# A change to a kernel

A Trainium2 kernel in raw Bass. Each change is traced through the code before it is run; then its result is given, and at the end why.

## The inputs

From the reference program:

~~~python
D_MODEL = 1024
BATCH = 1
SEQ = 256
DEPTH = 2
HEAD_DIM = 64
A_HEADS = D_MODEL // (4 * HEAD_DIM)
A_VDIM = 2 * HEAD_DIM
B_HEADS = D_MODEL // (2 * HEAD_DIM)
C_HEADS = D_MODEL // HEAD_DIM
Q_BLOCK = 128
N_GROUPS = 4
EXPERTS_PER_GROUP = 4
N_EXPERTS = N_GROUPS * EXPERTS_PER_GROUP
TOP_K = 2
D_EXPERT = D_MODEL
MOE_BLOCK = 128
EPS = 1e-6
N_EVEN = (DEPTH + 1) // 2
N_ODD = DEPTH // 2
kernel_name = 'hybrid_diff_stickbreak_fox_hmoe'
_drawn_inputs = setup_inputs
def setup_inputs(seed: int = 0) -> dict:
    key = jax.random.key(seed)
    ks = iter(jax.random.split(key, 32))
    nrm = lambda shape, scale: jax.random.normal(next(ks), shape, jnp.float32) * scale
    gain = lambda shape: 1.0 + nrm(shape, 0.02)
    d = D_MODEL
    return {
        'x': nrm((BATCH, SEQ, d), 1.0),
        'norm_mix_g': gain((DEPTH, d)),
        'norm_ffn_g': gain((DEPTH, d)),
        'ab_w_in': nrm((N_EVEN, d, 3 * d), d ** -0.5),
        'a_q_gain': gain((N_EVEN, HEAD_DIM)),
        'a_k_gain': gain((N_EVEN, HEAD_DIM)),
        'a_lam_q1': nrm((N_EVEN, HEAD_DIM), 0.1),
        'a_lam_k1': nrm((N_EVEN, HEAD_DIM), 0.1),
        'a_lam_q2': nrm((N_EVEN, HEAD_DIM), 0.1),
        'a_lam_k2': nrm((N_EVEN, HEAD_DIM), 0.1),
        'a_subln_g': gain((N_EVEN, A_VDIM)),
        'ab_w_out': nrm((N_EVEN, d, d), d ** -0.5),
        'c_w_in': nrm((N_ODD, d, 3 * d + C_HEADS), d ** -0.5),
        'c_b_f': jax.random.uniform(next(ks), (N_ODD, C_HEADS), jnp.float32, 2.0, 5.0),
        'c_q_gain': gain((N_ODD, HEAD_DIM)),
        'c_k_gain': gain((N_ODD, HEAD_DIM)),
        'c_w_out': nrm((N_ODD, d, d), d ** -0.5),
        'moe_w_group': nrm((DEPTH, d, N_GROUPS), d ** -0.5),
        'moe_b_group': nrm((DEPTH, N_GROUPS), 0.01),
        'moe_w_router': nrm((DEPTH, d, N_EXPERTS), d ** -0.5),
        'moe_b_router': nrm((DEPTH, N_EXPERTS), 0.01),
        'moe_w_gate': nrm((DEPTH, N_EXPERTS, d, D_EXPERT), d ** -0.5),
        'moe_w_up': nrm((DEPTH, N_EXPERTS, d, D_EXPERT), d ** -0.5),
        'moe_w_down': nrm((DEPTH, N_EXPERTS, D_EXPERT, d), D_EXPERT ** -0.5),
    }
def setup_inputs(seed=0):
    import zlib
    import numpy as np
    out = dict(_drawn_inputs(seed))
    spreads = {}
    factors = {'a_lam_k2': 3.506,
     'c_q_gain': 8.0,
     'c_k_gain': 5.213,
     'moe_b_group': 4.358,
     'moe_b_router': 5.781}
    for name, (base, spread) in spreads.items():
        noise = np.random.default_rng([zlib.crc32(name.encode()), seed]).standard_normal(out[name].shape)
        drawn = base * np.exp(spread * noise) if base else spread * noise
        out[name] = __import__('jax').numpy.asarray(drawn.astype(out[name].dtype))
    for name, factor in factors.items():
        out[name] = (out[name] * factor).astype(out[name].dtype)
    return out
~~~

## The kernel

This version passes the check below. Parts that the changes do not touch are left out, as marked.

~~~python
import math
from contextlib import ExitStack
import concourse.bass as bass
from concourse import mybir
F32 = mybir.dt.float32
F32R = mybir.dt.float32r
BF16 = mybir.dt.bfloat16
I32 = mybir.dt.int32
ALU = mybir.AluOpType
ACT = mybir.ActivationFunctionType
AX_X = mybir.AxisListType.X
P = 128
D = 1024
T = 256
NT = T // P
NC = D // P
HALF = D // 2
SUB = NC // 2
COLS = 512
UNITS = 6
UNIT = SUB * D
HD = 64
A_HEADS, B_HEADS, C_HEADS = 4, 8, 16
JOBS = 8
# ... lines 25 to 35 stand in the diff
USES = [sum(1 for s, _ in PLACES if s == slot) for slot in range(RING + 1)]
SLOTS = 64
# ... lines 38 to 43 left out
STEPS = 2 * UNITS
SCALE = HD ** -0.5
ROOTS_EVEN = 5
EVEN_UNITS = [("norm", 0), ("norm", 4), ("v", 0), ("scaled", 8), ("plain", 12), ("v", HALF)]
ODD_UNITS = [("norm", 0), ("norm", 4), ("norm", 8), ("norm", 12), ("v", 0), ("v", HALF)]
PLAN = [EVEN_UNITS, ODD_UNITS]
class LayerSignals:
    def __init__(self, nc, ctx, layer, shared):
        def sem(name):
            return ctx.enter_context(nc.semaphore(f"{name}_{layer}"))
        self.rsq_in = shared["rsq_in"]
        self.rsq_guess = shared["rsq_guess"]
        self.hn_ready = shared["hn_ready"]
        self.w_high = shared["w_high"]
        self.w_low = shared["w_low"]
        self.out_psum = shared["out_psum"]
# ... lines 60 to 80 stand in the diff
        self.xt_psum = sem("xt_psum")
        self.xt_ready = sem("xt_ready")
# ... lines 83 to 91 left out
        self.y_high = sem("y_high")
        self.y_low = sem("y_low")
        self.scattered = sem("scattered")
        self.moe_out = sem("moe_out")
        self.unit_loaded = [sem(f"unit_loaded{u}") for u in range(RING + 1)]
        self.unit_used = [sem(f"unit_used{u}") for u in range(RING + 1)]
# ... lines 98 to 109 left out
def trunk(nc, x, norm_mix_g, norm_ffn_g, ab_w_in, a_q_gain, a_k_gain, a_lam_q1, a_lam_k1, a_lam_q2,
          a_lam_k2, a_subln_g, ab_w_out, c_w_in, c_b_f, c_q_gain, c_k_gain, c_w_out, moe_w_group,
          moe_b_group, moe_w_router, moe_b_router, moe_w_gate, moe_w_up, moe_w_down, out):
    with ExitStack() as ctx:
        def sb(name, shape, dt=F32):
            return ctx.enter_context(nc.sbuf_tensor(name, shape, dt))
        def sem(name):
# ... lines 117 to 126 stand in the diff
        hn_at = nc.sbuf_base - 4 * NT * D
# ... lines 128 to 138 stand in the diff
        qkT_at = nc.sbuf_base - 4 * 16 * T
        v_sb = sb("v_sb", [P, NT, D])
# ... lines 141 to 146 stand in the diff
        squares = [pT_flat[:, COLS * i:COLS * (i + 1)] for i in range(2)]
        probs_flat = probs.rearrange("p a b -> p (a b)")
# ... lines 149 to 159 left out
        bias_at = nc.sbuf_base - 2 * A_HEADS * SW
        def over_bias(name, n, at):
            return nc.alloc_sbuf_tensor_at(name, [96, n], BF16, offset=bias_at + at)
# ... lines 163 to 168 left out
        gain_mix = sb("gain_mix", [P, LAYERS, NC])
        gain_ffn = sb("gain_ffn", [P, LAYERS, NC])
# ... lines 171 to 176 left out
        wf3 = sb("wf3", [P, NC, 96])
        b_f = sb("b_f", [96, 1])
        w_rt = sb("w_rt", [P, LAYERS, NC, NR])
# ... lines 180 to 185 stand in the diff
        nmax = sb("nmax", [P, 2, 4])
        rsum = sb("rsum", [P, 2, 4])
        rinv = sb("rinv", [P, 2, 4])
        forget = [probs_flat[0:96, T * i:T * (i + 1)] for i in range(5)]
        root_parts = probs_flat[0:96, 5 * T:5 * T + T // 2].bitcast(BF16)
        cum = [over_bias(f"cum{i}", T, 2 * T * i) for i in range(3)]
# ... lines 192 to 199 stand in the diff
        picked = v_flat[:, 386:418].rearrange("p (t g e) -> p t g e", t=NT, g=N_GROUPS)
        beats = v_flat[:, 192:256].rearrange("p (k t e) -> p k t e", k=2, t=NT)
        weight_of = v_flat[:, 256:256 + NT * (ROUNDS * N_EXPERTS + 1)].rearrange("p (t e) -> p t e", t=NT)
        chosen_bf = sb("chosen_bf", [P, NT, N_EXPERTS], BF16)
        most = sb("most", [P, 2])
# ... lines 205 to 223 stand in the diff
        SUB_BANKS = [bank[7], bank[4]]
# ... lines 225 to 253 left out
        rows_low = sem("rows_low")
# ... lines 255 to 261 stand in the diff
        CONSTS = 20
# ... lines 263 to 267 left out
        SUBLN, SUB_AT = 4, JOBS - 2
# ... lines 269 to 273 left out
        def rows(w):
            return w.rearrange("(h p s) n -> h p s n", h=2, s=SUB)
        def whole(layer, u):
            return layer == 0 and u == 0
        def split(layer, u):
            return u if layer == 0 else UNITS - 1 + u + 1
# ... lines 280 to 286 stand in the diff
            return job + max(0, job - A_HEADS) if layer == 0 else 2 * job
# ... lines 288 to 290 left out
        def place(k, u):
            return PLACES[UNITS * k + u]
        def turns(octet, k):
            return octet * OCTET + k
        def used(s, octet, k, u):
            slot, lap = place(k, u)
            return s.unit_used[slot], octet * USES[slot] + (lap + 1)
        def spread_by(layer, j):
            groups, first = norm_steps[layer], max(norm_steps[layer] + 2, STEPS - norm_steps[layer])
            return max(0, -(-groups * (j - first + 1) // (STEPS - first)))
        def spread(column, shape):
            return column.to_broadcast(shape)
        def by_chunk(normed, t, h, s):
            return normed[:, t, HALF * h:HALF * (h + 1)].rearrange("p (q s) -> p s q", s=SUB)[:, s, :]
        def gains(table, layer, h, n):
            g = table[:, layer, SUB * h:SUB * (h + 1)]
# ... lines 307 to 313 left out
        def _(sp):
            for t in range(NT):
                sp.dma_start(x_sb[:, t, :], x[0, t * P:(t + 1) * P, :]).then_inc(x_loaded, 16)
            def load(dst, src, signal):
                sp.dma_start(dst, src).then_inc(signal, 16)
            def load_win(layer, u):
                for h in range(2):
                    sp.dma_start(win_view(u)[:, SUB * h:SUB * (h + 1), :],
                                 rows(w_in[layer])[h, :, :, COLS * u:COLS * (u + 1)]
                                 ).then_inc(layers[layer].unit_loaded[u], 16)
# ... lines 324 to 328 left out
            def load_unit(layer, slot, u, e):
                w = (moe_w_gate, moe_w_up, moe_w_down)[u // 2][layer]
                src = w[bass.ds(e, 1)].rearrange("e (h p s) n -> (e h) p (s n)", h=2, s=SUB)[u % 2]
                sp.dma_start(ring[slot][:, :], src).then_inc(layers[layer].unit_loaded[slot], 16)
# ... lines 333 to 349 left out
            for j, g in enumerate((a_lam_q1, a_lam_k1, a_lam_q2, a_lam_k2)):
                load(lam_in[:, j, :], g[0].partition_broadcast(P), params_loaded)
            for i in range(LAYERS):
                load(b_rt[:, i, 0:N_GROUPS], moe_b_group[i].partition_broadcast(P), router_loaded)
                load(b_rt[:, i, N_GROUPS:NR], moe_b_router[i].partition_broadcast(P), router_loaded)
                for w, c, n in ((moe_w_group, 0, N_GROUPS), (moe_w_router, N_GROUPS, N_EXPERTS)):
                    for h in range(2):
                        load(w_rt[:, i, SUB * h:SUB * (h + 1), c:c + n], rows(w[i])[h],
                             router_loaded)
            sp.wait_ge(forget_zeroed, 2)
            for g in range(3):
                load(b_f[32 * g:32 * g + C_HEADS, :], c_b_f[0].rearrange("(p a) -> p a", a=1),
                     forget_loaded)
                for h in range(2):
                    load(wf3[:, SUB * h:SUB * (h + 1), 32 * g:32 * g + C_HEADS],
                         rows(c_w_in[0])[h, :, :, 3 * D:3 * D + C_HEADS], forget_loaded)
# ... lines 366 to 377 stand in the diff
                sp.wait_ge(slots_ready, layer + 1)
                last_octet = sp.value_load(last_octets[0:1, layer:layer + 1],
                                          min_val=N_EXPERTS // OCTET - 1,
                                          max_val=ROUNDS * N_EXPERTS // OCTET - 1)
                with sp.Fori(0, last_octet) as octet:
                    first = (octet & (N_EXPERTS // OCTET - 1)) * OCTET
                    next_first = ((octet + 1) & (N_EXPERTS // OCTET - 1)) * OCTET
                    for i in [*range(RING + 1, OCTET_UNITS), *range(RING + 1)]:
                        slot, lap = PLACES[i]
                        k, u = i // UNITS, i % UNITS
                        if i > RING:
                            sp.wait_ge(s.unit_used[slot], octet * USES[slot] + lap)
                        else:
                            sp.wait_ge(s.unit_used[slot], octet * USES[slot] + USES[slot])
                        sp.nop(nofuse=True)
                        load_unit(layer, slot, u, (first if i > RING else next_first) + k)
                for i in range(RING + 1, OCTET_UNITS):
                    slot, lap = PLACES[i]
                    sp.wait_ge(s.unit_used[slot], last_octet * USES[slot] + lap)
                    load_unit(layer, slot, i % UNITS, N_EXPERTS - OCTET + i // UNITS)
                if layer + 1 < LAYERS:
                    for u in range(UNITS):
                        sp.wait_ge(s.unit_used[u], last_octet * USES[u] + USES[u])
                        load_win(layer + 1, u)
            for q in range(4):
                sp.wait_ge(layers[-1].moe_out, q + 1)
                t, h = q // 2, q % 2
                sp.dma_start(out[0, t * P:(t + 1) * P, HALF * h:HALF * (h + 1)],
                             x_sb[:, t, HALF * h:HALF * (h + 1)]).then_inc(out_stored, 16)
            sp.wait_ge(out_stored, 64)
        @block.gpsimd
        def _(pool):
# ... lines 410 to 452 left out
            for g in range(3):
                part = sel_head[32 * g:32 * (g + 1), :]
                last = select(part, part, [[-1, 32]], ALU.not_equal, 0, 1, 1.0)
# ... lines 456 to 459 left out
        def _(act):
# ... lines 461 to 465 left out
                act.wait_ge(act_step, steps[0])
# ... lines 467 to 476 stand in the diff
                                   ACT.Copy).then_inc(s.w_high, 1)
# ... lines 478 to 481 left out
                               ).then_inc(s.rsq_guess, 1)
# ... lines 483 to 489 stand in the diff
                s = layers[layer]
                banks = score_banks(layer, j)
                if is_b(layer, j):
# ... lines 493 to 502 stand in the diff
                    act.activation(z, z, ACT.Ln, bias=1.0).then_inc(s.b_ln, 1)
                    return
                for m in range(2):
                    slot = 2 * (j % 2) + m
# ... lines 507 to 510 left out
                    for i in range(NT):
                        k = 2 * m + i
                        last = act.activation(probs[:, slot, map_cols(i)], b[:, map_cols(i)], ACT.Exp,
                                              bias=nmax[:, j % 2, k:k + 1],
                                              accum_out=rsum[:, j % 2, k:k + 1])
                    last.then_inc(s.exp_done, 1)
            def second(layer, j):
                s = layers[layer]
                if is_b(layer, j):
                    slots_free(layer, j)
                    for m in range(2):
                        slot = 2 * (j % 2) + m
                        act.wait_ge(s.t_psum, maps_before(layer, j) + m + 1)
                        act.activation(probs[:, slot, :], score_banks(layer, j)[m][:, 0:SW], ACT.Exp
                                       ).then_inc(s.exp_done, 1)
# ... lines 526 to 539 stand in the diff
                s = layers[layer]
                for t in range(NT):
                    if layer == 0:
                        act.wait_ge(x_loaded, 16 * NT)
                    else:
                        act.wait_ge(layers[layer - 1].moe_out, 2 * (t + 1))
# ... lines 546 to 552 stand in the diff
                    part = slice(SUB * h, SUB * (h + 1))
                    act.activation(h_high[:, part, :], hT[:, part, :], ACT.Copy
                                   ).then_inc(tokens_high, 1)
                done = 0
# ... lines 557 to 565 stand in the diff
                        act.activation(squares[done % 2],
                                       qkT[:, c:c + 2, :].rearrange("p a b -> p (a b)"), ACT.Square
# ... lines 568 to 579 left out
                for i in range(JOBS + 2):
                    if i < JOBS:
                        exponentials(layer, i)
                    if 1 <= i < JOBS + 1:
# ... lines 584 to 586 left out
                    if layer == 0 and i == SUB_AT:
                        root_guess(s, roots_before(layer, "sub"), P, 0, T)
# ... lines 589 to 595 stand in the diff
                    root_guess(s, roots_before(layer, f"ffn{t}"), P, t, t + 1, 1.0 / D)
                    act.wait_ge(s.hn_ready, 4 * layer + NT + t + 1)
                    act.activation(fn_parts[0][:, t, :], x_sb[:, t, :], ACT.Copy,
# ... lines 599 to 603 left out
                    act.activation(fn_parts[1][:, t, :], rest, ACT.Copy).then_inc(rows_mid, 1)
                def leave_gathered(n):
                    act.wait_ge(s.gathered, n)
                    act.activation(gathered_sb, MISC[:, :], ACT.Copy).then_inc(s.gather_out, 1)
# ... lines 608 to 614 left out
                with act.Fori(0, last_octet + 1) as octet:
                    for k in range(OCTET):
                        now, after = turns(octet, k + 1), turns(octet, k + 2)
                        act.wait_ge(*used(s, octet, k, 1))
                        act.activation(sig, GATE[:, :], ACT.Exp, scale=-1.0).then_inc(s.gate_exp, 1)
# ... lines 620 to 622 left out
                        act.activation(y_high[:, :], Y[:, :], ACT.Copy,
                                       scale=w_slot[:, k % 2:k % 2 + 1]).then_inc(s.y_high, 1)
        @block.vector
        def _(dve):
# ... lines 627 to 643 left out
            def leave_transposed(layer, n, table, groups, first_bank):
                s = layers[layer]
                for g in groups:
                    t, h = g // 2, g % 2
                    dve.wait_ge(s.ht_psum, 8 * layer + 4 * n + g + 1)
                    tt(hT[:, SUB * h:SUB * (h + 1), P * t:P * (t + 1)],
                       bank[first_bank + g][:, :].rearrange("p (c t) -> p c t", c=SUB),
                       gains(table, layer, h, P), ALU.mult).then_inc(s.ht_ready, 1)
# ... lines 652 to 662 left out
            def mixed_and_normed(layer):
                s = layers[layer]
                def add(q):
                    dve.wait_ge(s.out_psum, 4 * layer + q + 1)
                    xq = x_sb[:, q // 2, HALF * (q % 2):HALF * (q % 2 + 1)]
                    tt(xq, bank[2 + q][:, :], xq, ALU.add).then_inc(s.x_mixed, 1)
# ... lines 669 to 677 left out
                def low(t):
# ... lines 679 to 719 left out
            def first(layer, j):
                s = layers[layer]
                if is_b(layer, j):
# ... lines 723 to 729 stand in the diff
                                                       score_banks(layer, j)[m][:, map_cols(i)],
# ... lines 731 to 733 left out
            def second(layer, j):
                s = layers[layer]
                slot = 2 * (j % 2)
                if is_b(layer, j):
                    dve.wait_ge(s.b_ln, j - A_HEADS + 1)
                    for m in range(2):
                        z = pT[:, slot + m, :]
                        own(stt(z, score_banks(layer, j)[m][:, 0:SW], 0.0, z, ALU.max, ALU.add))
                        diagonal = z.rearrange("p (b k) -> p b k", b=3)[:, 0:3:2, :]
                        tt(diagonal, diagonal,
# ... lines 744 to 750 stand in the diff
                    for i in range(NT):
                        p1 = probs[:, slot, map_cols(i)]
                        last = ts(p1, p1, rinv[:, j % 2, i:i + 1], None, ALU.mult)
                    own(last)
                    for i in range(NT):
                        p1, p2 = probs[:, slot, map_cols(i)], probs[:, slot + 1, map_cols(i)]
# ... lines 757 to 759 left out
                for m in range(2):
                    for i in range(NT):
                        k = 2 * m + i
                        p1 = probs[:, slot + m, map_cols(i)]
                        last = ts(p1, p1, rinv[:, j % 2, k:k + 1], None, ALU.mult)
                    last.then_inc(s.p_ready, 1)
            def third(layer, j):
                s = layers[layer]
                if layer == 0:
# ... lines 769 to 775 stand in the diff
                    part = slice(SUB * h, SUB * (h + 1))
                    dve.wait_ge(tokens_high, 2 * layer + h + 1)
                    tt(h_low[:, part, :], hT[:, part, :], h_high[:, part, :].bitcast(F32),
                       ALU.subtract).then_inc(tokens_low_made, 1)
            def weights_low(layer, u):
                s = layers[layer]
                for h in range(2):
                    part = slice(SUB * h, SUB * (h + 1))
                    dve.wait_ge(s.w_high, 2 * split(layer, u) + h - 1)
                    tt(w_low[u][:, part, :], win_view(u)[:, part, :],
                       w_high[u % 2][:, part, :].bitcast(F32), ALU.subtract).then_inc(s.w_low, 1)
# ... lines 787 to 896 left out
            def make_take(layer, n):
# ... lines 898 to 900 left out
                last.then_inc(layers[layer].take_ready, 1)
            def make_give(layer, n):
# ... lines 903 to 906 left out
                last.then_inc(layers[layer].give_ready, 1)
            def leave_tokens(layer, n):
                g = gain_ffn[:, layer, :].rearrange("p (h s a) -> p s h a", h=2, a=1)
                dve.wait_ge(layers[layer].xt_psum, n)
                tt(xT, MISC[:, :].rearrange("p (s h t) -> p s h t", s=SUB, h=2),
                   g.to_broadcast([P, SUB, 2, SLOTS]), ALU.mult).then_inc(layers[layer].xt_ready, 1)
# ... lines 913 to 915 left out
            for layer in range(LAYERS):
                s = layers[layer]
# ... lines 918 to 923 left out
                for j in range(STEPS):
                    kind, at = PLAN[layer][j // 2]
                    to_split = j // 2 + 1 if j % 2 == 0 and j // 2 + 1 < UNITS else None
                    if to_split and j > 0:
                        weights_low(layer, to_split)
                    for g in range(spread_by(layer, j - 1), spread_by(layer, j)):
                        dve.wait_ge(s.root_spread, g + 1)
                        is_k = 1 if 2 * g >= spreads else 0
# ... lines 932 to 938 stand in the diff
                        c = at + 2 * (j % 2)
                        dst = qkT[:, c:c + 2, :].rearrange("p a b -> p (a b)")
                    if kind == "scaled":
                        ts(dst, bank[j % 2][:, :], SCALE, None, ALU.mult).then_inc(s.proj_out, 1)
                    else:
                        nc.vector.tensor_copy(dst, bank[j % 2][:, :]).then_inc(s.proj_out, 1)
# ... lines 945 to 984 left out
                low, lowest = mixed_and_normed(layer)
# ... lines 986 to 993 left out
                with dve.Fori(0, last_octet + 1) as octet:
                    for k in range(OCTET):
                        make_take(layer, turns(octet, k + 1))
                        dve.wait_ge(s.gate_exp, turns(octet, k + 1))
                        ts(sig, sig, 1.0, None, ALU.add).then_inc(s.gate_step, 1)
                        dve.wait_ge(s.gate_step, octet * (2 * OCTET) + (2 * k + 1))
                        nc.vector.reciprocal(sig, sig).then_inc(s.gate_step, 1)
                        dve.wait_ge(s.gate_step, octet * (2 * OCTET) + (2 * k + 2))
                        tt(sig, GATE[:, :], sig, ALU.mult).then_inc(s.gate_act, 1)
                        dve.wait_ge(s.gate_act, turns(octet, k + 1))
                        dve.wait_ge(*used(s, octet, k, 3))
                        tt(hid, UP[:, :], sig, ALU.mult).then_inc(s.hid_ready, 1)
# ... lines 1006 to 1014 left out
                        dve.wait_ge(s.y_high, turns(octet, k + 1))
                        stt(y_low[:, :], Y[:, :], w_slot[:, k % 2:k % 2 + 1],
                            y_high[:, :].bitcast(F32), ALU.mult, ALU.subtract).then_inc(s.y_low, 1)
# ... lines 1018 to 1022 left out
        def _(pe):
            mm = nc.tensor.matmul
            def tokens_across(layer, n, groups, first_bank):
                s = layers[layer]
                for g in groups:
# ... lines 1028 to 1030 left out
                    else:
                        pe.wait_ge(s.x_mixed, 4 * layer + g + 1)
                    for c in range(SUB):
                        last = nc.tensor.transpose(bank[first_bank + g][:, P * c:P * (c + 1)],
                                                   by_chunk((hn, x_sb)[n], t, h, c), ident[:, :])
                    last.then_inc(s.ht_psum, 1)
            def scores(layer, j):
                s = layers[layer]
# ... lines 1039 to 1041 left out
                else:
                    cq, ck = j, JOBS + j
# ... lines 1044 to 1052 stand in the diff
                        mm(banks[m][:, 0:T], qkT[r, ck, 0:P], qkT[r, cq, 0:T], start=True,
                           stop=False, skip_group_check=True)
                    for m in range(2):
                        r = slice(HD * m, HD * (m + 1))
                        mm(banks[m][:, T:SW], qkT[r, ck, P:T], qkT[r, cq, P:T], start=False,
                           stop=False, skip_group_check=True).then_inc(s.scores_psum, 1)
# ... lines 1059 to 1069 left out
                for i in range(NT):
                    for m in range(2):
# ... lines 1072 to 1075 left out
                        if i == NT - 1:
                            last.then_inc(s.scores_psum, 1)
            def across(layer, j):
                s = layers[layer]
                n = maps_before(layer, j)
                for m in range(maps_before(layer, j + 1) - n):
                    slot = 2 * (j % 2) + m
                    pe.wait_ge(s.p_ready, n + m + 1)
                    if is_b(layer, j):
                        b, soft = score_banks(layer, j)[m], pT[:, slot, :]
# ... lines 1086 to 1094 left out
                    for k in range(3):
                        last = nc.tensor.transpose(bank[m][:, P * k:P * (k + 1)],
                                                   probs[:, slot, P * k:P * (k + 1)], ident[:, :])
                    last.then_inc(s.t_psum, 1)
# ... lines 1099 to 1111 stand in the diff
                    heads = [(slice(0, P), P * j, P)]
                else:
                    at = HALF + P * (j - A_HEADS) if layer == 0 else P * j
                    heads = [(slice(HD * m, HD * (m + 1)), at + HD * m, HD) for m in range(2)]
                for k in range(NT):
                    for m, (r, col, n) in enumerate(heads):
                        w = source[:, slot + m, 0:T] if k == 0 else source[:, slot + m, T:SW]
                        last = mm(O_BANK[r, P * k:T], v_sb[:, k, col:col + n], w, start=(k == 0),
                                  stop=(k == NT - 1), skip_group_check=True)
                last.then_inc(s.o_psum, 1)
# ... lines 1122 to 1137 left out
            for layer in range(LAYERS):
# ... lines 1139 to 1142 left out
                pe.wait_ge(s.ht_ready, 8 * layer + 4)
                if layer == 1:
                    pe.wait_ge(forget_loaded, FORGET)
                    for c in range(NC):
                        last = mm(O_BANK[0:96, 0:T], wf3[:, c, :], hT[:, c, :], start=(c == 0),
                                  stop=(c == NC - 1))
# ... lines 1149 to 1161 left out
                for j in range(STEPS):
                    kind, at = PLAN[layer][j // 2]
                    u = j // 2
                    if spread_by(layer, j):
# ... lines 1166 to 1172 stand in the diff
                        pe.wait_ge(s.unit_loaded[u], WIN)
                        products = [(win_view(u), hT)]
                    else:
                        pe.wait_ge(s.w_high, 2 * split(layer, u))
                        pe.wait_ge(tokens_high, 2 * layer + 2)
                    for n, (w, x_part) in enumerate(products):
# ... lines 1179 to 1183 left out
                        for half in range(1 if kind == "v" else 2):
                            for c in range(NC):
                                if kind == "v":
                                    t = j % 2
                                    last = mm(bank[j % 2][:, :], x_part[:, c, P * t:P * (t + 1)],
                                              w[:, c, :], start=(n == 0 and c == 0),
                                              stop=(final and c == NC - 1))
                                    continue
                                col = P * (2 * (j % 2) + half)
                                last = mm(bank[j % 2][:, T * half:T * (half + 1)],
                                          w[:, c, col:col + P], x_part[:, c, :],
                                          start=(n == 0 and half == 0 and c == 0),
                                          stop=(final and c == NC - 1), skip_group_check=True)
                    last.then_inc(s.proj_psum, 1)
# ... lines 1198 to 1205 left out
                if layer == 1:
                    pe.wait_ge(s.cum_ready, 1)
# ... lines 1208 to 1214 stand in the diff
                        scores(layer, i + 1)
# ... lines 1216 to 1219 left out
                    if 1 <= i < JOBS + 1:
                        across(layer, i - 1)
                    if layer == 0 and i == SUB_AT + 2:
                        sub_spread(s)
# ... lines 1224 to 1231 stand in the diff
                        last = mm(bank[2 + q][:, :], oT[:, c, P * t:P * (t + 1)],
                                  wout_view(c // SUB)[:, c % SUB, HALF * h:HALF * (h + 1)], start=(c == 0),
                                  stop=(c == NC - 1))
                    last.then_inc(s.out_psum, 1)
# ... lines 1236 to 1240 left out
                for i in range(NT):
                    for h in range(2):
                        if i == 1 and h == 0:
                            tokens_across(layer, 1, (3,), 0)
                        pe.wait_ge(s.ht_ready, 8 * layer + 4 + 2 * i + h + 1)
                        for c in range(SUB * h, SUB * (h + 1)):
                            last = mm(MISC[:, NR * i:NR * (i + 1)], hT[:, c, P * i:P * (i + 1)],
                                      w_rt[:, layer, c, :], start=(c == 0), stop=(c == NC - 1))
# ... lines 1249 to 1274 left out
                def tokens_out(n):
                    pe.wait_ge(s.gather_out, n)
                    for c in range(SUB):
                        part = gathered_sb.rearrange("p (q s) -> p s q", s=SUB)[:, c, :]
                        last = nc.tensor.transpose(MISC[:, P * c:P * (c + 1)], part, ident[:, :])
                    last.then_inc(s.xt_psum, 1)
                def two_halves(b, left, octet, turn, units):
                    for h, u in enumerate(units):
                        slot, lap = place(turn, u)
                        pe.wait_ge(s.unit_loaded[slot], octet * (USES[slot] * 16)
# ... lines 1285 to 1290 left out
                        last.then_inc(s.unit_used[slot], 1)
                def scatter(count, k):
                    pe.wait_ge(s.giveT_ready, count)
                    pe.wait_ge(s.y_high, count)
                    pe.wait_ge(s.y_low, count)
# ... lines 1296 to 1309 left out
                with pe.Fori(0, last_octet + 1) as octet:
                    for k in range(OCTET):
# ... lines 1312 to 1327 left out
                        for c in range(SUB):
                            part = hid.rearrange("p (q s) -> p s q", s=SUB)[:, c, :]
# ... lines 1330 to 1341 left out
def kernel(**inputs):
# ... lines 1343 to 1347 left out
    for name in INPUTS:
        a = np.ascontiguousarray(inputs[name])
        arrays[f"in_{name}"] = a
        args.append(nc.dram_tensor(f"in_{name}", a.shape, mybir.dt.from_np(a.dtype),
                                   kind="ExternalInput").ap())
    args.append(nc.dram_tensor("out_0", (1, T, D), F32, kind="ExternalOutput").ap())
# ... lines 1354 to 1356 left out
~~~

## The check

Each version is built for the chip and then run in the instruction-level simulator with its race detector on. The run must end, and the outputs must be finite and agree with the reference within bounds. A version can fail by a data race, a semaphore race, a deadlock, NaN or inf, wrong values, a read of memory that it has not written, or a refusal by the build. The simulator fills memory that was never written with NaN and refuses most reads of bytes that still belong to an earlier tile. The race detector takes semaphore waits and drains, with what follows from them, as order. Queue order serves between TensorE's matmuls and transposes, except in the row-tile case below; on another engine it does not order a compute instruction's write after an earlier compute instruction's read, whatever the distance. It also counts as data races, when nothing orders them, two engines on one PSUM bank and 32-partition quadrant, reads included; two matmuls from different row tiles of one tiling mode into one bank and quadrant; and two Pool instructions in which different Q7 cores both read or both write the same 16 partitions, the cores being counted from each operand's start partition. A wait on an engine's compute instruction covers its earlier compute instructions. Most reads of SBUF or PSUM bytes last written under another tensor's name are refused, padding included.

## Change 1, to the kernel above

~~~diff
--- before.py
+++ after.py
@@ -25,11 +25,12 @@
 N_GROUPS, PER_GROUP = 4, 4
 N_EXPERTS = N_GROUPS * PER_GROUP
 NR = N_GROUPS + N_EXPERTS
-RING = 9
+RING = 10
 SPARE = RING
+OWN, OVER_V, WOUT = UNITS, UNITS + 1, UNITS + 2
 OCTET = 8
 OCTET_UNITS = OCTET * UNITS
-LAPS = (10, 10, 10, 9, 9)
+LAPS = (11, 10, 9, 9, 9)
 SLOT_OF_UNIT = [slot for slots in LAPS for slot in range(slots)]
 PLACES = [(slot, SLOT_OF_UNIT[:i].count(slot)) for i, slot in enumerate(SLOT_OF_UNIT)]
 assert len(PLACES) == OCTET_UNITS and LAPS[0] == RING + 1
@@ -60,21 +61,21 @@
         self.x_mixed = shared["x_mixed"]
         self.ht_psum = shared["ht_psum"]
         self.ht_ready = shared["ht_ready"]
-        self.proj_psum = sem("proj_psum")
-        self.proj_out = sem("proj_out")
+        self.proj_psum = shared["proj_psum"]
+        self.proj_out = shared["proj_out"]
+        self.o_psum = shared["o_psum"]
+        self.o_ready = shared["o_ready"]
+        self.scores_psum = shared["scores_psum"]
+        self.exp_done = shared["exp_done"]
         self.squared = sem("squared")
         self.sumsq_psum = sem("sumsq_psum")
         self.root_done = sem("root_done")
         self.root_spread = sem("root_spread")
         self.root_applied = sem("root_applied")
-        self.scores_psum = sem("scores_psum")
         self.max_ready = sem("max_ready")
-        self.exp_done = sem("exp_done")
         self.p_ready = sem("p_ready")
         self.t_psum = sem("t_psum")
         self.pt_act = sem("pt_act")
-        self.o_psum = sem("o_psum")
-        self.o_ready = sem("o_ready")
         self.take_ready = sem("take_ready")
         self.gathered = sem("gathered")
         self.gather_out = sem("gather_out")
@@ -117,10 +118,10 @@
             return ctx.enter_context(nc.semaphore(name))
         def rounded(name, shape, at):
             return nc.alloc_sbuf_tensor_at(name, shape, F32R, offset=at)
-        ring, ring_at = [], []
-        for slot in range(RING):
-            ring.append(sb(f"ring{slot}", [P, UNIT]))
-            ring_at.append(nc.sbuf_base - 4 * UNIT)
+        ring, ring_at = [None] * (RING + 1), [None] * (RING + 1)
+        for slot in (*range(UNITS), OWN, WOUT, WOUT + 1):
+            ring[slot] = sb(f"ring{slot}", [P, UNIT])
+            ring_at[slot] = nc.sbuf_base - 4 * UNIT
         x_sb = sb("x_sb", [P, NT, D])
         hn = sb("hn", [P, NT, D])
         oT = hn[:, :, :].rearrange("p a (b t) -> p (a b) t", t=T)
@@ -128,11 +129,11 @@
         hT = sb("hT", [P, NC, T])
         hT_at = nc.sbuf_base - 4 * NC * T
         assert hT_at - hn_at == 4 * NT * D and 4 * (NT * D + NC * T) == 4 * UNIT
-        ring.append(nc.alloc_sbuf_tensor_at("ring_spare", [P, UNIT], F32, offset=hn_at))
+        ring[SPARE] = nc.alloc_sbuf_tensor_at("ring_spare", [P, UNIT], F32, offset=hn_at)
         h_high = rounded("h_high", [P, NC, T], hn_at)
         h_low = rounded("h_low", [P, NC, T], hT_at)
         w_low = [rounded(f"w_low{u}", [P, NC, COLS], ring_at[u]) for u in range(UNITS)]
-        w_high = [rounded(f"w_high{i}", [P, NC, COLS], ring_at[UNITS + i])
+        w_high = [rounded(f"w_high{i}", [P, NC, COLS], ring_at[WOUT + i])
                   for i in range(2)]
         o_squares = hT[:, 0:A_HEADS, :]
         qkT = sb("qkT", [P, 16, T])
@@ -141,6 +142,8 @@
         v_at = nc.sbuf_base - 4 * NT * D
         attention = sb("attention", [P, 8, SW])
         attention_at = nc.sbuf_base - 4 * 8 * SW
+        assert attention_at == v_at + 4 * NT * D
+        ring[OVER_V] = nc.alloc_sbuf_tensor_at("ring_over_v", [P, UNIT], F32, offset=v_at)
         probs = attention[:, 0:4, :]
         pT = attention[:, 4:8, :]
         pT_flat = pT.rearrange("p a b -> p (a b)")
@@ -180,6 +183,7 @@
         b_rt = sb("b_rt", [P, LAYERS, NR])
         ssq = sb("ssq", [P, 2 * NT])
         root_x = sb("root_x", [P, T])
+        root_at = nc.sbuf_base - 4 * T
         root_ln = sb("root_ln", [P, T])
         root_y = sb("root_y", [P, T])
         root_t = root_ln
@@ -192,8 +196,8 @@
         cum_neg = over_bias("cum_neg", SW, 6 * T)
         def part(name, at):
             return nc.alloc_sbuf_tensor_at(name, [P, NT, D], BF16, offset=at)
-        fn_parts = [part("fn_high", v_at), part("fn_mid", v_at + 2 * NT * D),
-                    part("fn_low", attention_at)]
+        fn_parts = [part(f"fn_{name}", qkT_at + 2 * NT * D * i)
+                    for i, name in enumerate(("high", "mid", "low"))]
         v_flat = attention[:, :, :].rearrange("p a b -> p (a b)")[:, NT * D:]
         lg = v_flat[:, 0:NT * NR].rearrange("p (t n) -> p t n", t=NT)
         rt = v_flat[:, 64:64 + 14 * NT * 4].rearrange("p (k t n) -> p k t n", k=14, t=NT)
@@ -205,19 +209,21 @@
         slot_of = sb("slot_of", [P, NT, ROUNDS * N_EXPERTS + 1])
         last_octets = sb("last_octets", [P, LAYERS], I32)
         qk_flat = qkT[:, :, :].rearrange("p a b -> p (a b)")
-        xT = qk_flat[:, 0:512].rearrange("p (s h t) -> p s h t", s=SUB, h=2)
+        x_flat = x_sb[:, :, :].rearrange("p a b -> p (a b)")
+        gathered_sb = x_flat[:, 0:512]
+        xT = x_flat[:, 512:1024].rearrange("p (s h t) -> p s h t", s=SUB, h=2)
+        sig = x_flat[:, 1024:1536]
+        hid = sig
+        hidT = x_flat[:, 1536:2048].rearrange("p (s t) -> p s t", s=SUB)
+        rest = qk_flat[:, 3 * D:4 * D]
+        y_high = rounded("y_high", [P, HALF], qkT_at + 4 * 3 * D)
+        y_low = rounded("y_low", [P, HALF], qkT_at + 4 * (3 * D + HALF))
         take = nc.alloc_sbuf_tensor_at("take", [P, NT, SLOTS], BF16,
-                                       offset=attention_at + 4 * (NT * D + 512))
-        giveT = [rounded(f"giveT{i}", [P, T], qkT_at + 4 * (1024 + T * i)) for i in range(2)]
-        give = qk_flat[:, 768:1024].rearrange("p (t s) -> p t s", t=NT)
-        gathered_sb = qk_flat[:, 1536:2048]
-        sig = qk_flat[:, 2048:2560]
-        hid = qk_flat[:, 2560:3072]
-        hidT = qk_flat[:, 3072:3584].rearrange("p (s t) -> p s t", s=SUB)
-        y_high = rounded("y_high", [P, HALF], qkT_at + 4 * 3584)
-        y_low = rounded("y_low", [P, HALF], attention_at + 2 * NT * D)
-        w_slot = attention[:, :, :].rearrange("p a b -> p (a b)")[:, D + HALF:D + HALF + 2]
-        rest = qk_flat[:, 2048:2048 + D]
+                                       offset=attention_at + 4 * (NT * D + 424))
+        w_slot = v_flat[:, 496:498]
+        give = v_flat[:, 512:768].rearrange("p (t s) -> p t s", t=NT)
+        giveT = [rounded(f"giveT{i}", [P, T], root_at + 4 * T * i) for i in range(2)]
+        unread = [qk_flat[:, HALF * i:HALF * (i + 1)] for i in range(2 * NT)]
         bank = [ctx.enter_context(nc.psum_tensor(f"bank{i}", [P, COLS], F32)) for i in range(8)]
         ACC, GATE, UP, Y, MISC = bank[0:4], bank[4], bank[5], bank[6], bank[7]
         O_BANK, SUM_BANK = bank[6], bank[7]
@@ -255,7 +261,8 @@
         rank_psum = sem("rank_psum")
         shared = {name: sem(name) for name in (
             "rsq_in", "rsq_guess", "hn_ready", "w_high", "w_low",
-            "out_psum", "x_mixed", "ht_psum", "ht_ready")}
+            "out_psum", "x_mixed", "ht_psum", "ht_ready",
+            "proj_psum", "proj_out", "o_psum", "o_ready", "scores_psum", "exp_done")}
         layers = []
         for i in range(LAYERS):
             layers.append(LayerSignals(nc, ctx, i, shared))
@@ -280,7 +287,7 @@
         def win_view(u):
             return ring[u][:, :].rearrange("p (c n) -> p c n", c=NC)
         def wout_view(h):
-            return ring[UNITS + h][:, :].rearrange("p (c n) -> p c n", n=D)
+            return ring[WOUT + h][:, :].rearrange("p (c n) -> p c n", n=D)
         def expert_rhs(u, s, half):
             return ring[u][:, s * D + HALF * half:s * D + HALF * (half + 1)]
         def maps_before(layer, job):
@@ -366,12 +373,14 @@
             for layer in range(LAYERS):
                 s = layers[layer]
                 for u in range(UNITS):
-                    sp.wait_ge(s.proj_psum, 2 * u + 2)
+                    sp.wait_ge(s.proj_psum, STEPS * layer + 2 * u + 2)
                     load_unit(layer, u, u, 0)
                 load_wout(layer)
-                load_unit(layer, RING - 1, RING - 1 - UNITS, 1)
+                load_unit(layer, OWN, OWN - UNITS, 1)
+                sp.wait_ge(s.o_ready, JOBS * layer + JOBS)
+                load_unit(layer, OVER_V, OVER_V - UNITS, 1)
                 sp.wait_ge(s.out_psum, 4 * layer + 4)
-                for slot in range(UNITS, RING - 1):
+                for slot in (WOUT, WOUT + 1):
                     load_unit(layer, slot, slot - UNITS, 1)
                 sp.wait_ge(logits_psum, layer + 1)
                 load_unit(layer, SPARE, RING - UNITS, 1)
@@ -467,10 +476,11 @@
             def sum_squares(s, t):
                 act.activation(qk_flat[:, D * t:D * (t + 1)], x_sb[:, t, :], ACT.Square,
                                accum_out=ssq[:, t:t + 1]).then_inc(squares_summed, 1)
-            def weights_high(s, u):
+            def weights_high(layer, u):
+                s = layers[layer]
                 act.wait_ge(s.unit_loaded[u], WIN)
                 if u >= 2:
-                    act.wait_ge(s.proj_psum, 2 * (u - 1))
+                    act.wait_ge(s.proj_psum, STEPS * layer + 2 * (u - 1))
                 for h in range(2):
                     part = slice(SUB * h, SUB * (h + 1))
                     act.activation(w_high[u % 2][:, part, :], win_view(u)[:, part, :],
@@ -483,7 +493,7 @@
             def slots_free(layer, j):
                 s = layers[layer]
                 if j >= 2 and is_b(layer, j - 2):
-                    act.wait_ge(s.o_psum, j - 1)
+                    act.wait_ge(s.o_psum, JOBS * layer + j - 1)
                 elif j >= 2:
                     act.wait_ge(s.t_psum, maps_before(layer, j - 1))
             def exponentials(layer, j):
@@ -493,10 +503,10 @@
                     if j >= 2 and is_b(layer, j - 2):
                         act.wait_ge(s.t_psum, maps_before(layer, j - 1))
                     elif j >= 2:
-                        act.wait_ge(s.o_psum, j - 1)
+                        act.wait_ge(s.o_psum, JOBS * layer + j - 1)
                     z = pT[:, 2 * (j % 2):2 * (j % 2) + 2, :]
                     for m in range(2):
-                        act.wait_ge(s.scores_psum, 2 * j + m + 1)
+                        act.wait_ge(s.scores_psum, 2 * JOBS * layer + 2 * j + m + 1)
                         last = act.activation(z[:, m, :], banks[m][:, 0:SW], ACT.Abs)
                     own(last)
                     own(act.activation(z, z, ACT.Exp, scale=-1.0))
@@ -526,14 +536,14 @@
                     return
                 act.wait_ge(s.t_psum, maps_before(layer, j) + 1)
                 if j >= 2:
-                    act.wait_ge(s.o_psum, j - 1)
+                    act.wait_ge(s.o_psum, JOBS * layer + j - 1)
                 act.activation(pT[:, 2 * (j % 2), :], bank[0][:, 0:SW], ACT.Copy).then_inc(s.pt_act, 1)
             def output(layer, j):
                 s = layers[layer]
-                act.wait_ge(s.o_psum, j + 1)
+                act.wait_ge(s.o_psum, JOBS * layer + j + 1)
                 act.activation(oT[:, j, :], O_BANK[:, 0:T], ACT.Copy).then_inc(s.o_ready, 1)
                 if layer == 0 and j < A_HEADS:
-                    act.wait_ge(s.o_ready, j + 1)
+                    act.wait_ge(s.o_ready, JOBS * layer + j + 1)
                     act.activation(o_squares[:, j, :], oT[:, j, :], ACT.Square
                                    ).then_inc(s.o_squared, 1)
             for layer in range(LAYERS):
@@ -546,7 +556,7 @@
                     sum_squares(s, t)
                 root_guess(s, roots_before(layer, "mix"), P, 0, NT)
                 if not whole(layer, 0):
-                    weights_high(s, 0)
+                    weights_high(layer, 0)
                 act.wait_ge(s.ht_psum, 8 * layer + 4)
                 act.wait_ge(s.ht_ready, 8 * layer + 4)
                 for h in range(2):
@@ -557,9 +567,9 @@
                 for j in range(STEPS):
                     kind, first = PLAN[layer][j // 2]
                     if j % 2 == 0 and j // 2 + 1 < UNITS:
-                        weights_high(s, j // 2 + 1)
+                        weights_high(layer, j // 2 + 1)
                     if kind == "norm":
-                        act.wait_ge(s.proj_out, j + 1)
+                        act.wait_ge(s.proj_out, STEPS * layer + j + 1)
                         if done >= 2:
                             act.wait_ge(s.sumsq_psum, done - 1)
                         c = first + 2 * (j % 2)
@@ -589,7 +599,7 @@
                 for t in range(NT):
                     for h in range(2):
                         act.wait_ge(s.x_mixed, 4 * layer + 2 * t + h + 1)
-                        act.activation(qk_flat[:, HALF * h:HALF * (h + 1)],
+                        act.activation(unread[2 * t + h],
                                        x_sb[:, t, HALF * h:HALF * (h + 1)], ACT.Square,
                                        accum_out=ssq[:, 2 * t + h:2 * t + h + 1]
                                        ).then_inc(squares_summed, 1)
@@ -723,7 +733,7 @@
                     return
                 for m in range(2):
                     slot = 2 * (j % 2) + m
-                    dve.wait_ge(s.scores_psum, 2 * j + m + 1)
+                    dve.wait_ge(s.scores_psum, 2 * JOBS * layer + 2 * j + m + 1)
                     for i in range(NT):
                         k = 2 * m + i
                         last = nc.vector.tensor_reduce(nmax[:, j % 2, k:k + 1],
@@ -744,7 +754,7 @@
                            strict[:, :].rearrange("p (a k) -> p a k", a=1).to_broadcast([P, 2, P]),
                            ALU.mult).then_inc(s.p_ready, 1)
                     return
-                dve.wait_ge(s.exp_done, 2 * j + 2)
+                dve.wait_ge(s.exp_done, 2 * JOBS * layer + 2 * j + 2)
                 own(nc.vector.reciprocal(rinv[:, j % 2, :], rsum[:, j % 2, :]))
                 if layer == 0:
                     own(ts(rinv[:, j % 2, 2:4], rinv[:, j % 2, 2:4], neg_lam[:, :], None, ALU.mult))
@@ -769,7 +779,7 @@
                     return
                 dve.wait_ge(s.t_psum, maps_before(layer, j) + 2)
                 if j >= 2:
-                    dve.wait_ge(s.o_psum, j - 1)
+                    dve.wait_ge(s.o_psum, JOBS * layer + j - 1)
                 nc.vector.tensor_copy(pT[:, 2 * (j % 2) + 1, :], bank[1][:, 0:SW]).then_inc(s.pt_dve, 1)
             def tokens_low(layer):
                 for h in range(2):
@@ -932,7 +942,7 @@
                         q2 = qkT[:, 2 * g:2 * g + 2, :].rearrange("p a b -> p (a b)")
                         stt(q2, q2, g_qk[:, layer, is_k:is_k + 1], bank[2 + g % 4][:, :],
                             ALU.mult, ALU.mult).then_inc(s.root_applied, 1)
-                    dve.wait_ge(s.proj_psum, j + 1)
+                    dve.wait_ge(s.proj_psum, STEPS * layer + j + 1)
                     if kind == "v":
                         dst = v_sb[:, j % 2, at:at + COLS]
                     else:
@@ -1044,9 +1054,9 @@
                 if is_b(layer, j) and j == A_HEADS + 2:
                     pe.wait_ge(s.pt_act, A_HEADS)
                 elif is_b(layer, j) and j > A_HEADS + 2:
-                    pe.wait_ge(s.exp_done, 2 * (j - 2))
+                    pe.wait_ge(s.exp_done, 2 * JOBS * layer + 2 * (j - 2))
                 elif j >= 2:
-                    pe.wait_ge(s.exp_done, 2 * (j - 1))
+                    pe.wait_ge(s.exp_done, 2 * JOBS * layer + 2 * (j - 1))
                 if is_b(layer, j):
                     for m in range(2):
                         r = slice(HD * m, HD * (m + 1))
@@ -1099,13 +1109,13 @@
             def weighted_values(layer, j):
                 s = layers[layer]
                 if is_b(layer, j):
-                    pe.wait_ge(s.exp_done, 2 * j + 2)
+                    pe.wait_ge(s.exp_done, 2 * JOBS * layer + 2 * j + 2)
                 else:
                     pe.wait_ge(s.pt_act, j + 1)
                     if layer == 1:
                         pe.wait_ge(s.pt_dve, j + 1)
                 if j >= 1:
-                    pe.wait_ge(s.o_ready, j)
+                    pe.wait_ge(s.o_ready, JOBS * layer + j)
                 source = probs if is_b(layer, j) else pT
                 slot = 2 * (j % 2)
                 if layer == 0 and j < A_HEADS:
@@ -1166,7 +1176,7 @@
                         pe.wait_ge(s.root_done, 1)
                     spread_roots(spread_by(layer, j - 1), spread_by(layer, j))
                     if j >= 2:
-                        pe.wait_ge(s.proj_out, j - 1)
+                        pe.wait_ge(s.proj_out, STEPS * layer + j - 1)
                     high, low = w_high[u % 2], w_low[u]
                     products = [(high, h_high), (low, h_high), (high, h_low)]
                     if whole(layer, u):
@@ -1208,7 +1218,7 @@
                 else:
                     pe.wait_ge(tables_made, A_HEADS)
                 pe.wait_ge(s.root_applied, normed)
-                pe.wait_ge(s.proj_out, STEPS)
+                pe.wait_ge(s.proj_out, STEPS * layer + STEPS)
                 scores(layer, 0)
                 for i in range(JOBS + 2):
                     if i + 1 < JOBS:
@@ -1224,8 +1234,8 @@
                 if layer == 0:
                     pe.wait_ge(s.sub_applied, 2)
                 pe.wait_ge(wout_loaded, 32 * (layer + 1))
-                pe.wait_ge(s.o_ready, JOBS)
-                pe.wait_ge(s.exp_done, 2 * JOBS)
+                pe.wait_ge(s.o_ready, JOBS * layer + JOBS)
+                pe.wait_ge(s.exp_done, 2 * JOBS * layer + 2 * JOBS)
                 for q in range(4):
                     t, h = q // 2, q % 2
                     for c in range(NC):
~~~

### Trace

1. The hunks, in order.
- `RING` 9 to 10, `LAPS` to (11, 10, 9, 9, 9); new `OWN, OVER_V, WOUT` = 6, 7, 8.
- `proj_psum`, `proj_out`, `o_psum`, `o_ready`, `scores_psum`, `exp_done` become shared by the two layers.
- `ring` is filled by slot: 0-5, 6, 8 and 9 own memory, 10 lies over hn/hT, 7 lies over `v_sb` and part of `attention`; `w_high` goes to slots 8 and 9.
- `fn_parts` move to `qkT_at + 2 * NT * D * i`; `root_at` is new.
- `gathered_sb`, `xT`, `sig`, `hid`, `hidT` move into `x_sb`; `rest`, `y_high`, `y_low` into the last quarter of `qkT`; `take`, `w_slot`, `give` into `v_flat`; `giveT` over the root buffers; `unread` is four pieces of `qkT`.
- `wout_view` uses slots 8 and 9; SP loads slot 6, then 7 after `o_ready`, then 8 and 9.
- The ACT, DVE and PE waits on shared semaphores gain layer bases; `weights_high` takes the layer.
- The FFN square outputs go to `unread[2 * t + h]`.

2. Ring table. 11+10+9+9+9 = 48 = 8·6, so the assertion holds. Units 0-10 take slots 0-10 at lap 0, units 11-20 slots 0-9, 21-29 slots 0-8, 30-38 and 39-47 slots 0-8. `USES` is 5 for slots 0-8, 2 for slot 9, 1 for slot 10. In the SP loop, unit 11 waits slot 0 at `octet*5 + 1`, unit 20 slot 9 at `octet*2 + 1`, unit 47 slot 8 at `octet*5 + 4`. The next octet's unit 10 waits slot 10 at `octet + 1`. Each wait follows a use of the same slot whose unit index is lower, so no cycle appears.

3. Shared counters. Per layer `proj_psum` rises 12 (`STEPS`), `scores_psum` 16, `exp_done` 16, `o_psum` and `o_ready` 8. The changed bases are `STEPS * layer`, `2 * JOBS * layer` and `JOBS * layer`. In layer 1, j = 0 waits `proj_psum` at 13 and j = 11 at 24; the final `exp_done` wait is 32. Those agree with the increments.

4. Slot 7. Does its load land on live attention data? `v_sb` takes 8192 bytes and `attention` 12288 (SW = 384). `ring_over_v` takes 16384, thus all of `v_sb` and attention floats 0-2047. SP waits `o_ready` at `JOBS * layer + JOBS`. ACT's last `output` waits `o_psum` at 8, so PE has read all of `v_sb`, `probs` and `pT`. `v_flat` begins at float `NT*D` = 2048, just past the slot. The load is ordered.

5. Slot 7 on the way back. Layer 1 writes `v_sb` on DVE after `proj_psum`, which a later PE matmul raises, after PE's last read of slot 7. `squares[0]` is pT floats 0-511, exactly the newly covered part of pT; ACT writes it whole after `proj_out`. This closes.

6. `v_flat` layout. `take` is 2·64·2 = 256 bytes, floats 424-487; `picked` ends at 418; `w_slot` is 496-497; `give` is 512-767. No overlap is seen. `giveT` needs 2048 bytes from `root_at`, which are `root_x` and `root_ln`, 1024 each. No SBUF space is added by these aliases.

7. `x_sb` as scratch. Is the residual still needed after `gathered_sb` overwrites x floats 0-511? The lines that finish the MoE output (1018 to 1022) and those that may seed `ACC` (1249 to 1274) are left out, so this stays undecided.

8. `qkT` in the FFN section. In floats: `fn_high` covers 0-1023, `fn_mid` 1024-2047, `fn_low` 2048-3071, `rest` 3072-4095. Each part is [P, 2, 1024] in BF16, so one token block takes 512 floats. Hence `fn_high[:,0]` is 0-511, `fn_high[:,1]` 512-1023, `fn_mid[:,0]` 1024-1535, `fn_mid[:,1]` 1536-2047.
`unread[i]` covers floats 512·i to 512·i+511. So `unread[2]` is the bytes of `fn_mid[:,0]`. Does the square of t = 1 run before or after that part is written?

9. The ACT loop. `for t in range(NT):` holds `for h in range(2):` with the squares, and at the depth of `for h` come `root_guess(s, roots_before(layer, f"ffn{t}"), ...)`, the write of `fn_parts[0][:, t, :]` and `act.activation(fn_parts[1][:, t, :], rest, ACT.Copy).then_inc(rows_mid, 1)`. All of it is one body per t.
- t = 0: squares into floats 0-511 and 512-1023; `fn_high[:,0]` to 0-511; `fn_mid[:,0]` to 1024-1535.
- t = 1, h = 0: the square goes to `unread[2]`, floats 1024-1535, under the name `qkT`. It lands on `fn_mid[:,0]`, made one trip earlier.
- t = 1, h = 1: floats 1536-2047, where `fn_mid[:,1]` is written afterwards, harmless.
`fn_high[:,0]` is not hit at t = 1. Earlier, the dump used qk floats 0-1023 while the parts lay over `v_sb` and `attention`, so nothing collided.

10. Can `fn_mid[:,0]` be finished with by then? It is one of the three parts that the gather consumes, and the gather follows the routing, which needs the logits of both token blocks; those follow the t = 1 work. No rewrite of `fn_mid[:,0]` follows in the loop. So a later PE read meets 512 floats last written as `qkT`: squares where BF16 rows should be. The check refuses that read. The lines of the gather itself are left out.

11. Does an earlier reader make it a race? The third part is presumably formed by DVE (`lowest`) from `rest` and `fn_mid`. The t = 1 square's only printed wait is `x_mixed` at `4 * layer + 2 * t + h + 1`, which no reader of `fn_mid` raises. If DVE reads `fn_mid[:,0]` before it serves the t = 1 root, read and square are unordered, a data race. If DVE reads it after that root step, it follows the square through the root chain and meets foreign bytes. ACT cannot start t = 1 before it has `rest` for t = 0, so the DVE work that forms `rest` must precede the t = 1 root; the later `lowest` need not. The left-out lines 669 to 719 and 986 to 993 decide it.

12. Weighing. Slot 7 and the counters hold. The square of t = 1 overwrites `fn_mid[:,0]` on every schedule, in layer 0 already, so a pass is very unlikely. The certain consequence is a read of bytes that hold another tensor's data; a race between ACT's square and a DVE read of the same part is the strong alternative, possible from the unprinted order. The forecast is the refused read.

Verdict before the run: it reads memory that it has not written, or goes out of bounds (chance of passing: 4 in 100).

### Result

The version read memory that it had not written, or went out of bounds.

~~~text
RuntimeError: Attempt to read data for sbuf tensor fn_mid_66 (id: 71) accessed memory that's potentially conflicting with
  - qkT (line 116, 
~~~

## Trying a fix

Steps 8 to 10 found it: the message, cut after `line 116`, names `fn_mid_66` as read and `qkT` as the conflicting name. Each token block can dump its squares where its own `fn_high` and `fn_mid` follow; swapping the roles of `t` and `h` supplies that.

~~~diff
--- before.py
+++ after.py
@@ -600,5 +600,5 @@
                     for h in range(2):
                         act.wait_ge(s.x_mixed, 4 * layer + 2 * t + h + 1)
-                        act.activation(unread[2 * t + h],
+                        act.activation(unread[2 * h + t],
                                        x_sb[:, t, HALF * h:HALF * (h + 1)], ACT.Square,
                                        accum_out=ssq[:, 2 * t + h:2 * t + h + 1]
~~~

The squares of t = 0 take floats 0-511 and 1024-1535, those of t = 1 take 512-1023 and 1536-2047. Each piece is then rewritten as `fn_high[:, t]` or `fn_mid[:, t]`, so no finished part is hit. Counts and space stay the same. The square-to-root chain likely orders the rewrites. What remains open is a fault hidden behind this one, chiefly the residual in `x_sb` under the new scratch; a pass is more likely than not. Chance of passing: 72 in 100.

The patched version passed the check.

The run confirms that the refused read is gone; it was not run on a chip, and the ordering chain in the forecast rests on left-out lines. The patch cures the fault: each block's squares now land where that block's own parts follow. It gives up no part of the change and adds no wait. Reordering the pieces in the `unread` list would mend it as well. The run tested the hunks together, so it proves none of them alone.

## Why change 1 failed

The check states the rule: most reads of SBUF or PSUM bytes last written under another tensor's name are refused. It fits because nothing printed rewrites `fn_mid[:,0]` later in the layer. The reader is likely PE's gather or the DVE work for the third part.

By the code, a chip would be harmed too: FP32 squares would stand where BF16 rows of token block 0 belong (not run).

Before the change the squares used qk floats 0-1023, while the parts lay over `v_sb` and `attention`.

The trace in hindsight. The forecast was right. Step 9 decided it, by placing the square one trip after the part on the same floats. Step 11 slips in one clause, without effect on the forecast: it says that no reader of `fn_mid` raises `x_mixed`, but DVE, the reader that it presumes, raises it in `add`, so by the check's rule a DVE read placed before `add(2)` would be ordered before the square. The next sentence of step 11, which calls every DVE read before the t = 1 root unordered with the square, is too wide for the same reason. Step 10 guessed at the gather as reader and step 11 at the DVE order, both from left-out lines; the message does not settle the reader. Step 11's possible race on `fn_mid[:,0]` has no counterpart in the patched version, whose t = 1 squares no longer touch that block. Step 7 left the new scratch in `x_sb` undecided on left-out lines; the patched version keeps that scratch and passes, which closes the doubt for this check.

To carry over. When a dump output and tensors built up over loop trips share one buffer, list the byte range of each per trip and check that no later trip's dump falls on a part finished in an earlier trip and still to be read.
